# A change to a kernel

A Trainium2 kernel in Tile. Each change is traced through the code before it is run; then its result is given, and at the end why.

## The inputs

From the reference program:

~~~python
D_MODEL = 1024
BATCH = 1
SEQ = 256
DEPTH = 2
HEAD_DIM = 64
Q_BLOCK = 128
ROPE_THETA = 10000.0
NORM_EPS = 1e-6
A_HEADS = 8
A_KV_HEADS = 2
IDX_HEADS = 4
IDX_DIM = 64
DSA_TOPK = 256
B_HEADS = 8
B_KV_HEADS = 2
SWA_WINDOW = 128
C_HEADS = 8
C_KV_HEADS = 2
CMP_STRIDE = 16
CMP_LEN = 2 * CMP_STRIDE
CMP_HIDDEN = 128
SLC_BLOCK = 64
SLC_TOPN = 16
NSA_WINDOW = 512
D_HEADS = 8
Q_LORA = 256
KV_LORA = 128
NOPE_DIM = 64
ROPE_DIM = 32
V_DIM = 64
N_EVEN = (DEPTH + 1) // 2
N_ODD = DEPTH // 2
AB_SPLITS = (A_HEADS * HEAD_DIM, A_KV_HEADS * HEAD_DIM, A_KV_HEADS * HEAD_DIM, IDX_HEADS * IDX_DIM, IDX_DIM, IDX_HEADS, A_HEADS * HEAD_DIM, B_HEADS * HEAD_DIM, B_KV_HEADS * HEAD_DIM, B_KV_HEADS * HEAD_DIM, B_HEADS * HEAD_DIM)
AB_COLS = sum(AB_SPLITS)
AB_WIDTH = (A_HEADS + B_HEADS) * HEAD_DIM
CD_SPLITS = (C_HEADS * HEAD_DIM,) + (C_KV_HEADS * HEAD_DIM,) * 6 + (C_HEADS * 3, C_HEADS * HEAD_DIM, Q_LORA, KV_LORA, ROPE_DIM, D_HEADS * V_DIM)
DEPTH_2 = 1
N_MOD = 6
def setup_inputs(seed=0):
    out = dict(first_inputs(seed))
    for name, value in second_inputs(seed + 1).items():
        if name != "x":
            out[name + "_2"] = value
    return out
def setup_inputs(seed=0):
    import zlib
    import numpy as np
    out = dict(_drawn_inputs(seed))
    spreads = {}
    factors = {'a_qk_norm': 8.0,
     'a_kidx_norm': 3.982,
     'b_qk_norm': 8.0,
     'b_sinks': 64.0,
     'cd_norm': 4.69,
     'c_q_norm': 8.0,
     'c_k_norm': 8.0,
     'c_cmp_pe': 4.367,
     'd_q_lat_norm': 8.0,
     'd_kv_lat_norm': 7.853,
     'd_nope_norm': 8.0,
     'd_rope_norm': 8.0,
     'norm1_g_2': 40.739,
     'lambda_q1_2': 8.0,
     'lambda_k1_2': 8.0,
     'lambda_q2_2': 3.318,
     'lambda_k2_2': 8.0,
     'subln_g_2': 200.0,
     'pool_scale_2': 4.389,
     'norm2_g_2': 24.718,
     'b_router_group_2': 44.443,
     'b_router_expert_2': 48.363,
     'final_g_2': 25.505}
    for name, (base, spread) in spreads.items():
        noise = np.random.default_rng([zlib.crc32(name.encode()), seed]).standard_normal(out[name].shape)
        drawn = base * np.exp(spread * noise) if base else spread * noise
        out[name] = jnp.asarray(drawn.astype(out[name].dtype))
    for name, factor in factors.items():
        out[name] = (out[name] * factor).astype(out[name].dtype)
    return out
~~~

## The kernel

This version passes the check below. Parts that the changes do not touch are left out, as marked.

~~~python
from contextlib import ExitStack
import numpy as np
import concourse.bass as bass
import concourse.bacc as bacc
import concourse.tile as tile
from concourse import mybir
import concourse._compat as _compat
def _quiet(msg, *args, **kwargs):
    pass
_compat.warn_once_per_call_stack = _quiet
try:
    _compat.log.warn_once_per_call_stack = _quiet
# ... lines 13 to 20 left out
BF = mybir.dt.bfloat16
I32 = mybir.dt.int32
AF = mybir.ActivationFunctionType
OP = mybir.AluOpType
X = mybir.AxisListType.X
PSUM = bass.MemoryType.PSUM
S, D, T = 256, 1024, 2
# ... lines 28 to 33 left out
        self.at, self.n = {}, 0
    def add(self, name, n):
        self.at[name] = (self.n, n)
# ... lines 37 to 77 left out
W_OFF = {}
_o = 0
for _n, _k, _c in W_PLAN:
    W_OFF[_n] = (_o, _k, _c)
# ... lines 82 to 103 left out
def constants():
    f = np.float32
    c, m3 = np.zeros((128, CST.n), f), np.zeros((128, MSK.n), f)
    def put(name, a):
        F, to = (CST, c) if name in CST.at else (MSK, m3)
        o, n = F.at[name]
        to[:, o:o + n] = np.asarray(a, f).reshape(128, n)
# ... lines 111 to 147 left out
        left = w // 2
# ... lines 149 to 152 left out
    pm = pool.transpose(2, 0, 1).reshape(T, 128, 4, S).transpose(1, 2, 0, 3)
    return c, m3, np.ascontiguousarray(pm.reshape(128, -1))
def pack(a):
    f = np.float32
    g = {k: np.asarray(v) for k, v in a.items()}
    w = np.empty((W_TOTAL,), f)
    def put(name, m):
        o, k, n = W_OFF[name]
        w[o:o + 128 * k * n].reshape(128, k * n)[:] = m
    def ktile(m):
# ... lines 163 to 169 stand in the diff
            put(f"{nm}{i}", ktile(src[:, 512 * i:512 * i + 512]))
    put("cmp", np.concatenate([ktile(g["c_cmp_w1"][0, i]) for i in range(2)], 1))
    uq = g["d_w_uq"][0].reshape(256, 8, 96)
    uq = np.concatenate([uq[:, :, :64].reshape(256, 512), uq[:, :, 64:].reshape(256, 256)], 1)
    ukv = g["d_w_ukv"][0].reshape(128, 8, 128)
    ukv = np.concatenate([ukv[:, :, :64].reshape(128, 512), ukv[:, :, 64:].reshape(128, 512)], 1)
    put("lat", np.concatenate([ktile(uq), ukv], 1))
# ... lines 177 to 179 left out
    rows2 = np.concatenate([
# ... lines 181 to 192 left out
    assert cols.shape[1] == COLS.n
    gu = np.stack([g["w_gate_2"][0], g["w_up_2"][0]], 2)
    gu = gu.reshape(NE, 2, 4, 128, 1024).transpose(0, 1, 3, 2, 4).reshape(NE, 2, 128, 4096)
    dn = g["w_down_2"][0].reshape(NE, 4, 128, 1024).transpose(0, 2, 1, 3).reshape(NE, 128, 4096)
    cst, msk, pool = constants()
    out = dict(x=g["x"][0], wpre=w, rows=rows, rows2=rows2, rows3=rows3, cols=cols, cst=cst, msk=msk, poolm=pool, gu=gu, dn=dn,
# ... lines 199 to 220 stand in the diff
            rings.extend([es.enter_context(tc.tile_pool(name=name, bufs=n, side="right"))] * n)
    pools = {}
    wst = ExitStack()
    stop = (dbg or {}).get("stop")
    def dram(ap, off, dims):
        return bass.AP(tensor=ap.tensor, offset=ap.offset + off, ap=dims)
# ... lines 227 to 233 left out
        return v
    def al(tag, shape, dt=F32):
        pool, bufs = (pools["w"], BUFS_W) if tag in BUFS_W else (pools["sb"], pools["bufs"])
        t_ = pool.tile([128, SIZES[tag]], dt, name=tag, tag=tag, bufs=bufs[tag])
        return shaped(t_, shape)
    def pp(shape, tag="m"):
# ... lines 240 to 246 stand in the diff
    nc.scalar.dma_start(cst[:, :128], io["cst"][:, :128])
    nc.sync.dma_start(xt[0], io["x"][:128, :])
    warm = cp.tile([128, 1], F32, name="warm")
    V.memset(warm, 0.0)
    A.activation(warm, warm, AF.Exp)
    nc.scalar.dma_start(cols, io["cols"])
# ... lines 253 to 261 left out
    def K(name):
        return fld(cols, COLS, name)
    def R(name):
        return fld(rows, ROWS, name)
    ident = C("ident")
# ... lines 267 to 282 left out
    def stored(name, a, b):
        o, k, n = W_OFF[name]
        w = al("raw", [128, b - a])
        nc.sync.dma_start(w, dram(io["wpre"], o + a, [[k * n, 128], [1, b - a]]))
        return w
    halves = {}
    def split(w, shape):
        wh, wl = al("wh", shape, F32R), al("wl", shape, F32R)
        A.activation(wh, w, AF.Copy)
        halves[0] = halves.get(0, 0) + 1
        (G if halves[0] % 3 == 0 else V).tensor_tensor(wl, w, wh.bitcast(F32), OP.subtract)
        return wh, wl
    def accumulate(ps, pairs, name, q, start, stop):
# ... lines 296 to 299 left out
        wh, wl = split(w.rearrange("p (k n) -> p k n", k=2), [128, 2, n])
        for part, p in zip(pairs, ps):
            for j in range(2):
                xh, xl = part(q + j)
# ... lines 304 to 306 left out
    def project2(pairs, name, tag="m"):
        _, kk, n = W_OFF[name]
        ps = [pp([128, n], tag) for _ in pairs]
        for q in range(0, kk, 2):
            accumulate(ps, pairs, name, q, q == 0, q == kk - 2)
        return ps
    pools["w"] = wst.enter_context(tc.tile_pool(name="weights", bufs=1))
    first = {}
    for q in range(0, 8, 2):
# ... lines 316 to 322 stand in the diff
        nc.scalar.dma_start(mk, io["msk"])
        for dst, src in ((identb, ident), (caus, fld(mk, MSK, "caus")), (uppr, fld(mk, MSK, "upper")),
# ... lines 325 to 330 stand in the diff
        return ap[:, :, None].to_broadcast([ap.shape[0], ap.shape[1], n])
    def bm(ap, n):
        return ap[:, None, :].to_broadcast([ap.shape[0], n, ap.shape[1]])
    def open_pools(bufs, phase):
        st = ExitStack()
        pools["sb"] = st.enter_context(tc.tile_pool(name=f"work{phase}", bufs=1))
        pools["bufs"] = bufs
        return st
    psx = ExitStack()
    def open_psum(bufs, phase):
        pools["ps"] = psx.enter_context(tc.tile_pool(name=f"ps{phase}", bufs=2, space=PSUM))
        pools["psb"] = bufs
    adx = ExitStack()
    adp = adx.enter_context(tc.tile_pool(name="adps", bufs=1, space=PSUM))
    open_psum(PS_BUFS, 12)
    pre = open_pools(BUFS_12, 12)
    def rsq(src, n, scale, eps=EPS, out_=None, tag="s"):
        v, h, q = small(n, tag), small(n, tag), small(n, tag)
        y = small(n, tag) if out_ is None else out_
        V.tensor_scalar(v, src, scale, eps, op0=OP.mult, op1=OP.add)
# ... lines 351 to 358 stand in the diff
        junk = (mt("yb", [128, D], bufs=2) if "tr" not in pools["bufs"] else al("tr", [128, 512]).bitcast(BF))
        ss = small(1)
        V.scalar_tensor_tensor(junk, x, 1.0, x, op0=OP.mult, op1=OP.mult, accum_out=ss)
        return rsq(ss, 1, 1.0 / D, out_=out_)
    def transposes(srcs, evac, tag="m"):
        for i in range(0, len(srcs), 4):
            grp = srcs[i:i + 4]
            p = pp([grp[0].shape[1], len(grp), 128], tag)
            for q, s_ in enumerate(grp):
                PE.transpose(p[:, q, :], s_, ident)
# ... lines 369 to 389 stand in the diff
        if g is None:
            return cs, sn
        c = al("tab", [128, 2, w])
        G.tensor_tensor(c[:, 0], cs, g, OP.mult)
        G.tensor_tensor(c[:, 1, :half], sn[:, :half], g[:, half:], OP.mult)
        G.tensor_tensor(c[:, 1, half:], sn[:, half:], g[:, :half], OP.mult)
        return c[:, 0], c[:, 1]
    def rope_terms(z, groups, half, tag="tr"):
        nh = z.shape[1]
# ... lines 399 to 409 left out
    def heads(ap, n):
        return ap.rearrange("p (h d) -> p h d", h=n)
    def head_norm(z, p, rstd, nh, dim):
        sq = al("tr", [128, nh, dim])
        A.activation(sq, p, AF.Square, scale=rstd)
        ss = small(nh)
# ... lines 416 to 428 stand in the diff
        def ev(i, m, p):
            A.activation(qT[:, i:i + m, :], p, AF.Copy)
        transposes(blocks(q), ev)
        return qT
    def kbd_of(kds):
        res = []
        hm = C("hm")
        for i in range(0, len(kds), 2):
            m = min(2, len(kds) - i)
            kb = al("kbd", [128, m, 256])
            k4 = kb.rearrange("p m (a b) -> p m a b", a=2)
            def ev(_, n, p):
                V.tensor_tensor(k4, p[:, :, None, :].to_broadcast([128, m, 2, 128]),
                                hm[:, None, :, None].to_broadcast([128, m, 2, 128]), OP.mult)
            transposes(kds[i:i + m], ev)
# ... lines 444 to 470 stand in the diff
            for j in range(2):
                PE.transpose(p[:, kt, j, :], P[:, j, kt * 128:(kt + 1) * 128], ident)
        evacs[0] += 1
        if evacs[0] % 2:
# ... lines 475 to 488 stand in the diff
                m = mask(kt)
# ... lines 490 to 496 stand in the diff
            if i < len(items):
                next(items[i])
            if i >= depth:
# ... lines 500 to 526 stand in the diff
                if n == 1:
                    for t in range(T):
                        use(t, i, acc[i][t])
    def add_to_x(t, i, p):
        o = xt[t][:, i * 512:(i + 1) * 512]
        V.tensor_tensor(o, p, o, OP.add)
# ... lines 533 to 539 stand in the diff
                for t in range(T):
                    plan[i - 1][1](t, ps[t])
            ps = nxt
    def scaled(ap, n, f):
        evacs[1] += 1
        g = cp.tile([128, n], F32, name=f"scaled{evacs[1]}")
        later.append(lambda: V.tensor_scalar(g, ap, f, None, op0=OP.mult))
        return g
    aq_g, ak_g = scaled(R("aqk")[:, :64], 64, 0.125), R("aqk")[:, 64:]
# ... lines 549 to 561 stand in the diff
            tab = rope_tab(g, t, 32, "cos", "sin")
            z = al("tr", [128, 512])
            A.activation(z, p, AF.Copy, scale=s["rstd"])
            z3 = heads(z, 8)
            head_norm(z3, heads(p, 8), s["rstd"], 8, 64)
            t1, t2 = rope_terms(z3, [(0, 8, tab)], 32)
            V.tensor_tensor(z3, t1, t2, OP.add)
            s[nm] = qT_of(z)
        return post
    def ab0_post(t, p):
        s = AB[t]
        rstd = s["rstd"]
# ... lines 574 to 576 left out
        A.activation(z, p, AF.Copy, scale=rstd)
# ... lines 578 to 586 left out
    def ab2_post(t, p):
        s = AB[t]
        rstd = s["rstd"]
        tkb = rope_tab(bk_g, t, 32, "cos", "sin")
        z = al("tr", [128, 128])
        A.activation(z, p[:, :128], AF.Copy, scale=rstd)
        for nm, o in (("va", 128), ("vb", 256)):
            s[nm] = v_tile(2, "v", heads(p[:, o:o + 128], 2), rstd)
        z3 = heads(z, 2)
# ... lines 596 to 605 stand in the diff
        nk = 128 * nkt
        acc = al("acc", [128, nk])
        for p_ in range(2):
            sc = pp([128, 2, nk])
            for kt in range(nkt):
# ... lines 611 to 623 left out
        for i in range(8):
            V.max(m8, acc)
            V.match_replace(acc, m8, acc, -3.0e38)
            if i % 4 == 3:
                yield
        sel = pools["sb"].tile([128, 256], BF, name="sel", tag="sel", bufs=2)[:, :nk]
        V.tensor_scalar(sel, acc, -2.0e38, NEG, op0=OP.is_ge, op1=OP.mult)
        if t == 0:
            V.tensor_tensor(sel, sel, caus, OP.min)
# ... lines 633 to 646 stand in the diff
    mla = float(np.float32(96 ** -0.5))
    qn_g = scaled(R("nope")[:, :64], 64, mla)
    qr_g = scaled(R("rope")[:, :32], 32, mla)
    def cd1_post(t, p):
        s = CD[t]
        rstd = s["rstd"]
# ... lines 653 to 670 left out
    def cd3_post(t, p):
        s = CD[t]
        for nm, o in (("vs", 0), ("vw", 128)):
            s[nm] = v_tile(2, "v", heads(p[:, o:o + 128], 2), s["rstd"])
        s["g"] = s["keep"][:, 8:32]
        A.activation(s["g"], p[:, 256:280], AF.Tanh, scale=s["half"])
# ... lines 677 to 684 stand in the diff
        zl = al("tr", [128, 416])
        A.activation(zl, p, AF.Copy, scale=rstd)
        sq = al("tr", [128, 416])
        A.activation(sq, p, AF.Square, scale=rstd)
        ss = small(3)
        parts = ((0, 256), (256, 384), (384, 416))
# ... lines 691 to 698 left out
            V.tensor_tensor(lT, p_, b3(K("lat"), 128), OP.mult)
# ... lines 700 to 704 left out
    def latent_keys(t):
# ... lines 706 to 709 left out
        s["vm"] = v_tile(8, "vm", heads(pv_, 8), 1.0)
# ... lines 711 to 714 left out
        ss = small(8)
        V.tensor_reduce(ss, sq1, axis=X, op=OP.add)
# ... lines 717 to 724 left out
        yield
        transposes([km[:, i, :] for i in range(8)], evk)
        yield
    def latent_queries(t):
        s = CD[t]
# ... lines 730 to 738 stand in the diff
        A.activation(zr, heads(pr, 8), AF.Copy)
        sq1, sq2 = al("tr", [128, 8, 64]), al("tr", [128, 8, 32])
        A.activation(sq1, heads(pn, 8), AF.Square)
        A.activation(sq2, heads(pr, 8), AF.Square)
        ss = small(16)
# ... lines 744 to 759 left out
    cmp = {}
    def cmp_keys():
        nb = 15
        w2 = K("cw2")
        for c in range(2):
            fl = al("fl", [128, 16, 2 * nb])
            fl4 = fl.rearrange("p i (g n) -> p i g n", g=2)
            src = ktc[:, 2 * c:2 * c + 2, :].rearrange("p g (n i two) -> p i g n two", i=8, two=2)
# ... lines 768 to 777 left out
            zh, th = al("c5", [128, 2, nb]), al("c5", [128, 2, nb])
# ... lines 779 to 786 left out
            pr = pp([128, 64], "z")
            PE.matmul(pr, hs.rearrange("p h n -> p (h n)"), w2[:, 64 * c:64 * c + 64], start=True, stop=True)
            if c == 0:
# ... lines 790 to 792 left out
                ss = small(1, "sz")
# ... lines 794 to 796 left out
                tab = rope_tab(R("ck")[:, :64], 0, 32, "ccos", "csin")
# ... lines 798 to 806 left out
    def cd_compressed(t):
        s = CD[t]
        sc = pp([128, 128], "z")
        for p_ in range(4):
# ... lines 811 to 815 left out
        V.tensor_reduce(mx, w, axis=X, op=OP.max)
        V.tensor_scalar(mx, mx, -1.0e29, None, op0=OP.max)
        V.tensor_tensor(w, w, b3(mx, 16), OP.subtract)
        A.activation(w, w, AF.Exp)
        sm, rc = small(8, "sz"), small(8, "sz")
        V.tensor_reduce(sm, w, axis=X, op=OP.add)
# ... lines 822 to 861 stand in the diff
                for kt in range(t + 1):
                    o = sc[:, j, kt * 128:(kt + 1) * 128]
                    PE.matmul(o, s["qmT"][h // 4][:96, h % 4, :], CD[kt]["kmT"][h // 4][:96, h % 4, :],
# ... lines 865 to 871 stand in the diff
        for i, g in enumerate(gs):
            pb = pp([128, 512])
            PE.matmul(pb, ident[:, 32 * g:32 * g + 1].to_broadcast([128, 128]), ms, start=True, stop=True)
            A.activation(dst[:, 512 * i:512 * i + 512], pb, AF.Copy)
    cb = cp.tile([128, 8, 32], F32, name="cb")
    modT = cp.tile([128, 3, 4, 4], F32, name="modT")
    def modulation_start():
        ch, th, sc_ = (cp.tile([128, 8], F32, name=f"c{i}") for i in range(3))
        V.tensor_scalar(ch, K("c"), 0.5, None, op0=OP.mult)
        A.activation(th, ch, AF.Tanh)
        V.scalar_tensor_tensor(sc_, th, 1.0, ch, op0=OP.add, op1=OP.mult)
        V.tensor_copy(cb, b3(sc_, 32))
        G.memset(msg, 0.0)
    def modulation(part):
# ... lines 886 to 888 left out
        p = shaped(adp.tile([128, 512], F32, name="ada", tag="ada"), [128, 512])
        for g in range(4):
            o, _, n = W_OFF[f"ada{4 * part + g}"]
# ... lines 892 to 899 left out
        p = shaped(adp.tile([128, 512], F32, name="ada", tag="ada"), [128, 4, 128])
# ... lines 901 to 911 left out
    SB = [{}, {}]
    lam = cp.tile([128, 1], F32, name="lam")
    def lam_calc():
        pr = al("tr", [128, 2, 64])
        rows2 = al("rows2", [128, ROWS2.n])
# ... lines 917 to 921 left out
        V.tensor_reduce(sm, pr, axis=X, op=OP.add)
# ... lines 923 to 925 left out
    def modulated(t, gcol, hcol, xn, hT):
        r = row_rstd(xt[t])
        V.tensor_scalar(xn, xt[t], r, None, op0=OP.mult)
        def ev(i, n, p):
            for j in range(n):
                k = i + j
                if j % 2:
                    A.activation(hT[:, k, :], p[:, j, :], AF.Identity, bias=hcol[:, k:k + 1], scale=gcol[:, k:k + 1])
                else:
                    V.tensor_scalar(hT[:, k, :], p[:, j, :], gcol[:, k:k + 1], hcol[:, k:k + 1], op0=OP.mult, op1=OP.add)
        transposes(blocks(xn), ev)
    def rot_post(nm, scale):
        def post(t, p):
            s = SB[t]
            cs, sn = C("cosp")[:, 8 * t:8 * t + 8], C("sinp")[:, 8 * t:8 * t + 8]
            c4, s4 = (v[:, None, None, :].to_broadcast([128, 8, 2, 8]) for v in (cs, sn))
            z = al("tr", [128, 512])
            A.activation(z, p, AF.Copy, scale=scale)
            z3 = heads(z, 8)
            a, b = al("tr", [128, 8, 2, 8]), al("tr", [128, 8, 2, 8])
            z4 = z3[:, :, :16].rearrange("p h (a d) -> p h a d", a=2)
            V.tensor_tensor(a, z4, c4, OP.mult)
            V.tensor_tensor(b, z4, s4, OP.mult)
            V.tensor_tensor(z3[:, :, :8], a[:, :, 0], b[:, :, 1], OP.subtract)
            V.tensor_tensor(z3[:, :, 8:16], a[:, :, 1], b[:, :, 0], OP.add)
            if nm == "qT":
                s["qT"] = qT_of(z)
            else:
# ... lines 954 to 979 stand in the diff
        for g in range(4):
            pm_ = al("pm", [128, 2, 256])
            nc.scalar.dma_start(pm_.rearrange("p a b -> p (a b)"), io["poolm"][:, 512 * g:512 * g + 512])
            pd = pp([128, 256], "z")
            for kt in range(T):
# ... lines 985 to 987 left out
            po = pp([128, 256], "z")
# ... lines 989 to 994 left out
    def sb_pair(t, h):
        s = SB[t]
        ds_ = small(2)
        sc = pp([128, 2, 256])
        for kt in range(T):
            PE.matmul(sc[:, :, kt * 128:(kt + 1) * 128], s["qT"][:, h, :], SB[kt]["kb"][h], start=True, stop=True)
        nm = small(2)
        V.tensor_reduce(nm, sc, axis=X, op=OP.max, negate=True)
        P = al("P", [128, 2, 256])
# ... lines 1004 to 1006 left out
        rc = small(2)
# ... lines 1008 to 1011 left out
        PT = al("PT", [128, 2, 128])
        p = pp([128, 2, 128])
        for kt in range(T):
            PE.transpose(p[:, kt, :], P[:, 0, kt * 128:(kt + 1) * 128], ident)
        A.activation(PT, p, AF.Copy)
        po = s["po"]
# ... lines 1018 to 1024 stand in the diff
        A.activation(sq, po, AF.Square)
        ss = small(4)
        V.tensor_reduce(ss, sq, axis=X, op=OP.add)
        r = rsq(ss, 4, 1.0 / 128)
        V.tensor_scalar(r, r, 1.0 - (0.8 - 0.6), None, op0=OP.mult)
# ... lines 1030 to 1044 stand in the diff
            for g in list(gens):
                if next(g, "end") == "end":
                    gens.remove(g)
    def seq(*gens):
        for g in gens:
            yield from g
    def finish_debug():
        for t in range(T):
            nc.sync.dma_start(out[t * 128:(t + 1) * 128, :], xt[t])
        pre.close()
        wst.close()
# ... lines 1056 to 1127 stand in the diff
    run(staged([sb_pair(t, h) for t in range(T) for h in range(4)]), pooling())
    at(16)
    gate1.append(al("gate", [128, D]))
# ... lines 1131 to 1137 stand in the diff
    pre.close()
    wst.close()
    psx.close()
    adx.close()
    add_ring("ring_c", ring_c)
    for _ in range(ring_c):
        expert_load()
    mo = open_pools(BUFS_M, 4)
    mb = pools["sb"]
# ... lines 1147 to 1153 left out
        def tile(shape, dt, name, tag, bufs):
            turn[0] += 1
            return mp.tile(shape, dt, name=name, tag=("gu", "ga", "pm", "pd")[turn[0] % 4])
    pools["ps"], pools["psb"] = MoePs, {"m": 1}
    def mt(name, shape, dt=F32, bufs=1):
        return mb.tile(shape, dt, name=name, bufs=bufs)
# ... lines 1160 to 1170 left out
    def first_max(v, n):
        m, q, qm, oh = small(1), small(n), small(1), small(n)
        V.tensor_reduce(m, v, axis=X, op=OP.max)
        V.scalar_tensor_tensor(q, v, m, C("prio")[:, :n], op0=OP.is_equal, op1=OP.mult)
        V.tensor_reduce(qm, q, axis=X, op=OP.max)
        V.tensor_scalar(oh, q, qm, None, op0=OP.is_equal)
# ... lines 1177 to 1194 left out
        V.tensor_reduce(em, ei, axis=X, op=OP.max, negate=True)
        A.activation(ee, ei, AF.Exp, bias=em, accum_out=esum)
        V.reciprocal(er, esum)
        V.tensor_scalar(ee, ee, er, None, op0=OP.mult)
# ... lines 1199 to 1208 left out
        V.tensor_scalar(wv, o1, w1, None, op0=OP.mult)
        V.scalar_tensor_tensor(wv, o2, w2, wv, op0=OP.mult, op1=OP.add)
# ... lines 1211 to 1217 left out
        pr = pp([128, 32])
# ... lines 1219 to 1223 left out
        V.scalar_tensor_tensor(OV[t], RK[t], float(cap), a, op0=OP.is_ge, op1=OP.mult, accum_out=ovs[:, t:t + 1])
        V.scalar_tensor_tensor(RK[t], OV[t], 4000.0, RK[t], op0=OP.mult, op1=OP.add)
# ... lines 1226 to 1233 left out
    PE.matmul(pc, ones, ovb, start=True, stop=True)
# ... lines 1235 to 1259 left out
        pm = bank("pm", [128, 512])
# ... lines 1261 to 1269 left out
        xs = xe[:, :, 32 * (e % 4):32 * (e % 4) + 32]
# ... lines 1271 to 1274 left out
        th = mt("eth", [128, 128], bufs=2)
# ... lines 1276 to 1279 left out
        pd = bank("pd", [128, 512])
# ... lines 1281 to 1300 left out
        ss = small(1)
        A.activation(jk, fx, AF.Square, accum_out=ss)
# ... lines 1303 to 1365 left out
_INS = ["x", "wpre", "rows", "rows2", "rows3", "cols", "cst", "msk", "poolm", "gu", "dn", "badar", "fg", "wpool", "wr"]
# ... lines 1367 to 1370 left out
    io = {k: nc.dram_tensor(k, arrays[k].shape, F32, kind="ExternalInput").ap() for k in _INS}
# ... lines 1372 to 1376 left out
~~~

## The check

Each version is built for the chip and then run in the instruction-level simulator with its race detector on. The run must end, and the outputs must be finite and agree with the reference within bounds. A version can fail by a data race, a semaphore race, a deadlock, NaN or inf, wrong values, a read of memory that it has not written, or a refusal by the build. The simulator fills memory that was never written with NaN and refuses most reads of bytes that still belong to an earlier tile. Tile gives a tile its slot at its first write; tiles of one tag take their slots in the order in which the code first writes them, while other ready work may be reordered; a deadlock over slots is found when the kernel is built.

## Change 1, to the kernel above

~~~diff
--- before.py
+++ after.py
@@ -163,7 +163,10 @@
         return m.reshape(m.shape[0] // 128, 128, m.shape[1]).transpose(1, 0, 2).reshape(128, -1)
     for nm, src, plan in (("ab", g["ab_w_in"][0], AB_PLAN), ("cd", g["cd_w_in"][0], CD_PLAN)):
         for i, c in enumerate(plan):
-            put(f"{nm}{i}", ktile(np.concatenate([src[:, x:y] for x, y in c], 1)))
+            m = ktile(np.concatenate([src[:, x:y] for x, y in c], 1))
+            if i > 3:
+                m = m.reshape(128, 8, 4, 128).transpose(0, 2, 1, 3).reshape(128, -1)
+            put(f"{nm}{i}", m)
     for nm, src, n in (("abo", g["ab_w_out"][0], 2), ("cdo", g["cd_w_out"][0], 2), ("ada", g["w_ada_2"][0], 12),
                        ("in", g["w_in_2"][0], 4), ("out", g["w_out_2"][0], 2)):
         for i in range(n):
@@ -199,22 +202,21 @@
                badar=g["b_ada_2"][0].reshape(12, 512), wpool=wp, wr=wr)
     out["fg"] = g["final_g_2"].reshape(1, D)
     return {k: np.ascontiguousarray(v) for k, v in out.items()}
-SIZES = dict(q2=512, zg=512, kbd=512, v=130, vm=520, ktc=1024, mix=512, xT=512, P=512, PT=512, tr=512,
-             tab=128, qm=768, lT=384, vcb=512, kcb=128, c5=128, c2=128, fl=480, keep=32, s=16, sz=16, acc=256, xn=1024, pT=1024,
-             gate=1024, wsm=512, rows2=384, pm=512, pd=256, ada=512, adat=512, zt=512, raw=1024, wh=1024, wl=1024)
-BUFS_W = dict(raw=5, wh=3, wl=3, ada=4, adat=1)
-BUFS_12 = dict(q2=6, zg=4, kbd=8, v=5, vm=2, ktc=1, mix=4, xT=12, P=3, PT=3, tr=6, tab=6, qm=2, lT=2, vcb=1, kcb=1,
-               c5=5, c2=2, fl=1, keep=4, s=40, sz=12, acc=1, zt=1)
-BUFS_3 = dict(q2=2, zg=4, kbd=4, xT=12, P=4, PT=3, tr=6, keep=4, s=40, xn=1, pT=2, gate=1, wsm=1, pm=2, pd=2, rows2=1)
+SIZES = dict(q2=512, zg=1024, kbd=512, v=128, vm=512, ktc=1024, xT=1024, P=512, PT=512, tr=512, rb=256, lat=1024,
+             tab=128, qm=768, lT=384, vcb=512, kcb=128, c5=128, fl=480, keep=32, s=16, sz=16, acc=256, xn=1024, pT=1024,
+             gate=1024, wsm=512, rows2=384, pm=512, pd=256, ada=512, adat=512, zt=256, vu=512, raw=1024, wh=1024, wl=1024)
+BUFS_W = dict(raw=5, wh=3, wl=3, ada=3, adat=1)
+BUFS_12 = dict(q2=6, zg=2, kbd=8, v=5, vm=2, ktc=1, xT=6, P=3, PT=3, tr=6, rb=1, lat=2, tab=6, qm=2, lT=2, vcb=1, kcb=1,
+               c5=5, fl=1, keep=4, s=40, sz=12, acc=1, zt=4)
+BUFS_3 = dict(q2=2, vu=4, kbd=4, xT=6, P=4, PT=3, tr=6, keep=4, s=40, xn=1, pT=2, gate=1, wsm=1, pm=2, pd=2, rows2=1)
 BUFS_M = dict(s=40)
-PS_BUFS = dict(m=5, z=2)
-PS_BUFS_3 = dict(m=4, z=1, po=2)
+PS_BUFS = dict(m=4, z=1, po=2)
 def program(tc, io, out, dbg=None, cap=CAP, ring_b=2, ring_c=5):
     nc = tc.nc
     es = ExitStack()
     V, A, G, PE = nc.vector, nc.scalar, nc.gpsimd, nc.tensor
     cp = es.enter_context(tc.tile_pool(name="const", bufs=1))
-    xp = es.enter_context(tc.tile_pool(name="resid", bufs=1))
+    xres = es.enter_context(tc.tile_pool(name="resid", bufs=1))
     rings = []
     def add_ring(name, n):
         if n:
@@ -240,7 +242,7 @@
         return shaped(pools["ps"].tile([128, 512], F32, name=tag, tag=tag, bufs=pools["psb"][tag]), shape)
     def small(n, tag="s"):
         return al(tag, [128, n])
-    xt = [xp.tile([128, D], F32, name=f"x{t}") for t in range(T)]
+    xt = [xres.tile([128, D], F32, name=f"x{t}") for t in range(T)]
     cst = cp.tile([128, CST.n], F32, name="cst")
     cols = cp.tile([128, COLS.n], F32, name="cols")
     rows = cp.tile([128, ROWS.n], F32, name="rows")
@@ -316,7 +318,8 @@
         n = W_OFF["ab0"][2]
         first["ab0", q] = stored("ab0", q * n, q * n + 2 * n)
     load_rest()
-    identb, caus, uppr, ltri, ones = (cp.tile([128, 128], BF, name=nm) for nm in ("identb", "caus", "uppr", "ltri", "ones"))
+    identb, caus, uppr, ltri, ones, zerob = (cp.tile([128, 128], BF, name=nm)
+                                             for nm in ("identb", "caus", "uppr", "ltri", "ones", "zerob"))
     later = []
     def constants_on_chip():
         mk = al("tr", [128, MSK.n])
@@ -325,6 +328,7 @@
                          (ltri, fld(mk, MSK, "ltri"))):
             V.tensor_copy(dst, src)
         V.memset(ones, 1.0)
+        V.memset(zerob, 0.0)
         for f in later:
             f()
     def b3(ap, n):
@@ -351,8 +355,11 @@
         V.tensor_scalar(h, src, -0.5 * scale, -0.5 * eps, op0=OP.mult, op1=OP.add)
         V.tensor_scalar(y.bitcast(I32), v.bitcast(I32), -0.5, MAGIC, op0=OP.mult, op1=OP.add)
         for _ in range(3):
-            V.tensor_tensor(q, y, y, OP.mult)
-            V.tensor_tensor(q, q, h, OP.mult)
+            if n == 1:
+                V.tensor_scalar(q, y, y, h, op0=OP.mult, op1=OP.mult)
+            else:
+                V.tensor_tensor(q, y, y, OP.mult)
+                V.tensor_tensor(q, q, h, OP.mult)
             V.scalar_tensor_tensor(y, q, 1.5, y, op0=OP.add, op1=OP.mult)
         return y
     def row_rstd(x, out_=None):
@@ -369,21 +376,26 @@
             evac(i, len(grp), p)
     def blocks(ap):
         return [ap[:, i * 128:(i + 1) * 128] for i in range(ap.shape[1] // 128)]
-    def put_pair(pair, y, eng=None):
-        h, l = al("xT", [128, 4, 128], F32R), al("xT", [128, 4, 128], F32R)
+    def put_pair(pair, t, y, eng=None):
+        h, l = pair[0][:, :, t, :], pair[1][:, :, t, :]
         A.activation(h, y, AF.Copy)
         (eng or V).tensor_tensor(l, y, h.bitcast(F32), OP.subtract)
-        pair.append((h, l))
-    def of(pair):
-        return lambda k: tuple(v[:, k % 4, :] for v in pair[k // 4])
-    def x_transposed(t, gain):
-        pair = []
-        def ev(i, n, p):
-            y = al("tr", [128, n, 128])
-            V.tensor_tensor(y, p, b3(gain[:, i:i + n], 128), OP.mult)
-            put_pair(pair, y, G if i else V)
-        transposes(blocks(xt[t]), ev)
-        return pair
+    def new_pair():
+        return al("xT", [128, 4, T, 128], F32R), al("xT", [128, 4, T, 128], F32R)
+    def of(pairs, t):
+        return lambda k: tuple(v[:, k % 4, t, :] for v in pairs[k // 4])
+    def both(pairs):
+        return lambda k: tuple(v[:, k % 4].rearrange("p t n -> p (t n)") for v in pairs[k // 4])
+    def x_transposed(gain):
+        pairs = [new_pair(), new_pair()]
+        for i in range(2):
+            for t in range(T):
+                def ev(_, n, p):
+                    y = al("tr", [128, 4, 128])
+                    V.tensor_tensor(y, p, b3(gain[:, 4 * i:4 * i + 4], 128), OP.mult)
+                    put_pair(pairs[i], t, y, G if t else V)
+                transposes(blocks(xt[t][:, 512 * i:512 * i + 512]), ev)
+        return pairs
     def rope_tab(g, t, half, cosn, sinn):
         w = 2 * half
         cs, sn = C(cosn)[:, t * w:(t + 1) * w], C(sinn)[:, t * w:(t + 1) * w]
@@ -416,13 +428,6 @@
         V.tensor_reduce(ss, sq, axis=X, op=OP.add)
         r = rsq(ss, nh, 1.0 / dim)
         V.tensor_tensor(z, z, b3(r, dim), OP.mult)
-    def silu_half(p, half):
-        zg = al("zg", [128, 512])
-        A.activation(zg, p, AF.Copy, scale=half)
-        th = al("zt", [128, 512])
-        A.activation(th, p, AF.Tanh, scale=half)
-        V.scalar_tensor_tensor(zg, th, 1.0, zg, op0=OP.add, op1=OP.mult)
-        return zg
     def qT_of(q):
         n = q.shape[1] // 128
         qT = al("q2", [128, n, 128])
@@ -444,27 +449,33 @@
             res += [k4[:, j] for j in range(m)]
         return res
     def v_tile(nh, tag, p, scale):
-        v = al(tag, [128, nh, 65])
-        G.memset(v[:, :, 64:65], 1.0)
-        A.activation(v[:, :, :64], p, AF.Copy, scale=scale)
+        v = al(tag, [128, nh, 64])
+        A.activation(v, p, AF.Copy, scale=scale)
         return v
-    def softmax_pair(t, pair, score, vv, finish, sink=None):
+    def softmax_pair(t, pair, score, vv, acc, first=True, last=True, sink=None, gate=None):
         nkt = t + 1
         nk = 128 * nkt
         sc = pp([128, 2, nk])
         score(pair, sc)
-        nm = small(2)
+        nm, ss = small(2), small(2)
         V.tensor_reduce(nm, sc, axis=X, op=OP.max, negate=True)
-        es_ = None
         if sink is not None:
             V.tensor_tensor(nm, nm, sink[1][:, 2 * pair:2 * pair + 2], OP.min)
+        P = al("P", [128, 2, nk])
+        for j in range(2):
+            A.activation(P[:, j, :], sc[:, j, :], AF.Exp, bias=nm[:, j:j + 1], accum_out=ss[:, j:j + 1])
+        if sink is not None:
             es_ = small(2)
             V.tensor_tensor(es_, nm, sink[0][:, 2 * pair:2 * pair + 2], OP.add)
             A.activation(es_, es_, AF.Exp)
-        P = al("P", [128, 2, nk])
+            V.tensor_tensor(ss, ss, es_, OP.add)
+        yield
+        rs = small(2)
+        V.reciprocal(rs, ss)
+        if gate is not None:
+            V.tensor_tensor(rs, rs, gate(pair), OP.mult)
         for j in range(2):
-            A.activation(P[:, j, :], sc[:, j, :], AF.Exp, bias=nm[:, j:j + 1])
-        yield
+            V.tensor_scalar(P[:, j, :], P[:, j, :], rs[:, j:j + 1], None, op0=OP.mult)
         PT = al("PT", [128, nkt, 2, 128])
         p = pp([128, nkt, 2, 128])
         for kt in range(nkt):
@@ -475,14 +486,14 @@
             A.activation(PT, p, AF.Copy)
         else:
             V.tensor_copy(PT, p)
-        po = pp([128, 2, 65])
-        for j in range(2):
-            for kt in range(nkt):
-                PE.matmul(po[:, j, :], PT[:, kt, j, :], vv(2 * pair + j, kt), start=(kt == 0), stop=(kt == nkt - 1))
-        finish(pair, po, es_)
+        for kt in range(nkt):
+            for j in range(2):
+                PE.matmul(acc[64 * j:64 * j + 64, pair, :], vv(2 * pair + j, kt), PT[:, kt, j, :],
+                          start=(first and kt == 0), stop=(last and kt == nkt - 1), tile_position=(0, 64 * j),
+                          skip_group_check=True)
         yield
     evacs = [0, 0]
-    def gqa(t, qT, kb, vv, mask, finish, sink=None):
+    def gqa(t, qT, kb, vv, mask, acc, first=True, last=True, sink=None, gate=None):
         def score(pair, sc):
             for kt in range(t + 1):
                 o = sc[:, :, kt * 128:(kt + 1) * 128]
@@ -490,7 +501,7 @@
                 PE.matmul(o, qT()[:, pair, :], kb(pair // 2, kt), start=True, stop=(m is None))
                 if m is not None:
                     PE.matmul(o, identb, bm(m, 2), start=False, stop=True)
-        return [softmax_pair(t, p_, score, vv, finish, sink) for p_ in range(4)]
+        return [softmax_pair(t, p_, score, vv, acc, first, last, sink, gate) for p_ in range(4)]
     def staged(items, depth=2):
         items = list(items)
         for i in range(len(items) + depth):
@@ -500,27 +511,17 @@
                 for _ in items[i - depth]:
                     pass
             yield
-    def gated(m, zg):
-        G.tensor_tensor(m, m, zg, OP.mult)
-        return m
-    def norm_finish(mix):
-        def fin(pair, po, es_):
-            rs = small(2)
-            if es_ is not None:
-                V.tensor_tensor(es_, es_, po[:, :, 64], OP.add)
-                V.reciprocal(rs, es_)
-            else:
-                V.reciprocal(rs, po[:, :, 64])
-            V.tensor_tensor(heads(mix[:, pair * 128:(pair + 1) * 128], 2), po[:, :, :64], b3(rs, 64), OP.mult)
-        return fin
-    def mix_transposed(m, tag="m"):
-        pair = []
-        transposes(blocks(m), lambda i, n, p: put_pair(pair, p), tag)
-        return lambda k: tuple(v[:, k % 4, :] for v in pair[0])
+    def finish(accs, zg):
+        pair = new_pair()
+        for t in range(T):
+            y = al("tr", [128, 4, 128])
+            V.tensor_tensor(y, accs[t], zg[:, :, t, :], OP.mult)
+            put_pair(pair, t, y, G if t else V)
+        return pair
     def out_proj(parts, wn, order, use, tags):
         acc = [[pp([128, 512], tags[i]) for _ in range(T)] for i in range(2)]
         for n, half in enumerate(order):
-            ops = [parts[half](t) for t in range(T)]
+            ops = [(lambda k, t=t: tuple(v[:, k % 4, t, :] for v in parts[half])) for t in range(T)]
             for i in range(2):
                 for k in (4 * half, 4 * half + 2):
                     accumulate(acc[i], ops, f"{wn}{i}", k, n == 0 and k % 4 == 0, n == 1 and k % 4 == 2)
@@ -533,7 +534,7 @@
     def chunks(pairs, plan, between=lambda: None):
         ps = None
         for i in range(len(plan) + 1):
-            nxt = project2(pairs, plan[i][0]) if i < len(plan) else None
+            nxt = project2(pairs, plan[i][0], "m" if i % 2 else "po") if i < len(plan) else None
             if i == 0:
                 between()
             if ps is not None:
@@ -549,13 +550,20 @@
     bq_g, bk_g = scaled(R("bqk")[:, :64], 64, 0.125), R("bqk")[:, 64:]
     nsink = scaled(R("sinks"), 8, -1.0)
     AB = [{}, {}]
-    def start_layer(s, t, gain):
-        s["keep"] = al("keep", [128, 32])
-        s["rstd"], s["half"] = s["keep"][:, 0:1], s["keep"][:, 1:2]
-        s["xT"] = of(x_transposed(t, gain))
-    def start_norm(s, t):
-        row_rstd(xt[t], out_=s["rstd"])
-        V.tensor_scalar(s["half"], s["rstd"], 0.5, None, op0=OP.mult)
+    def start_norm(S_):
+        for t in range(T):
+            s = S_[t]
+            s["keep"] = al("keep", [128, 32])
+            s["rstd"], s["half"] = s["keep"][:, 0:1], s["keep"][:, 1:2]
+            row_rstd(xt[t], out_=s["rstd"])
+            V.tensor_scalar(s["half"], s["rstd"], 0.5, None, op0=OP.mult)
+    def half_rows(S_):
+        p = pp([128, T, 128], "z")
+        for t in range(T):
+            PE.matmul(p[:, t, :], S_[t]["half"].to_broadcast([128, 128]), ident, start=True, stop=True)
+        rb = al("rb", [128, 256])
+        V.tensor_copy(rb, p.rearrange("p t n -> p (t n)"))
+        return rb
     def q_post(S_, nm, g):
         def post(t, p):
             s = S_[t]
@@ -596,10 +604,23 @@
         head_norm(z3, heads(p[:, :128], 2), rstd, 2, 64)
         t1, t2 = rope_terms(z3, [(0, 2, tkb)], 32)
         s["kb0"], s["kb1"] = kbd_of(twice(t1, t2, 0, 2))
-    def z_chunk(S_, nm, wn):
-        ps = project2([S_[t]["xT"] for t in range(T)], wn, "z")
-        for t in range(T):
-            S_[t][nm] = silu_half(ps[t], S_[t]["half"])
+    def z_chunk(pairs, rb, wn):
+        zg = al("zg", [128, 4, T, 128])
+        xs = both(pairs)
+        for c in range(4):
+            w = stored(wn, 1024 * c, 1024 * c + 1024)
+            wh, wl = split(w.rearrange("p (k n) -> p k n", k=8), [128, 8, 128])
+            p = pp([128, 256], "z")
+            for k in range(8):
+                xh, xl = xs(k)
+                PE.matmul(p, wh[:, k, :], xh, start=(k == 0), stop=False)
+                PE.matmul(p, wh[:, k, :], xl, start=False, stop=False)
+                PE.matmul(p, wl[:, k, :], xh, start=False, stop=(k == 7))
+            u, th = al("zt", [128, 256]), al("zt", [128, 256])
+            V.tensor_tensor(u, p, rb, OP.mult)
+            A.activation(th, u, AF.Tanh)
+            V.scalar_tensor_tensor(zg[:, c].rearrange("p t n -> p (t n)"), th, 1.0, u, op0=OP.add, op1=OP.mult)
+        return zg
     def ab_select(t):
         s = AB[t]
         nkt = t + 1
@@ -633,14 +654,14 @@
         s["sel"] = sel
     def ab_b(t):
         s = AB[t]
-        s["mb"] = al("mix", [128, 512])
+        s["ob"] = pp([128, 4, 128], "po")
         return gqa(t, lambda: s["qbT"], lambda g, kt: AB[kt][f"kb{g}"], lambda h, kt: AB[kt]["vb"][:, h // 4, :],
-                       lambda kt: caus if kt == t else uppr, norm_finish(s["mb"]), sink=(R("sinks"), nsink))
+                   lambda kt: caus if kt == t else uppr, s["ob"], sink=(R("sinks"), nsink))
     def ab_a(t):
         s = AB[t]
-        s["ma"] = al("mix", [128, 512])
+        s["oa"] = pp([128, 4, 128], "po")
         return gqa(t, lambda: s["qaT"], lambda g, kt: AB[kt][f"ka{g}"], lambda h, kt: AB[kt]["va"][:, h // 4, :],
-                       lambda kt: s["sel"][:, kt * 128:(kt + 1) * 128], norm_finish(s["ma"]))
+                   lambda kt: s["sel"][:, kt * 128:(kt + 1) * 128], s["oa"])
     CD = [{}, {}]
     ktc = al("ktc", [128, 4, 256])
     cq_g = scaled(R("cq"), 64, 0.125)
@@ -677,8 +698,10 @@
         V.tensor_scalar(s["g"], s["g"], 0.5, 0.5, op0=OP.mult, op1=OP.add)
     lat = {}
     def lat_weights():
-        lat["q"] = [stored("lat", 768 * k, 768 * k + 768) for k in range(2)]
-        lat["kv"] = stored("lat", 1536, 2560)
+        o, _, n = W_OFF["lat"]
+        for nm, a, b in (("kv", 1536, 2560), ("q0", 0, 768), ("q1", 768, 1536)):
+            lat[nm] = al("lat", [128, b - a])
+            nc.sync.dma_start(lat[nm], dram(io["wpre"], o + a, [[n, 128], [1, b - a]]))
     def cd0_post(t, p):
         s = CD[t]
         rstd = s["rstd"]
@@ -730,9 +753,9 @@
         tabq = rope_tab(qr_g, t, 16, "cos32", "sin32")
         pn, pr = pp([128, 512]), pp([128, 256])
         for k in range(2):
-            PE.matmul(pn, s["lT"][:, k, :], lat["q"][k][:, :512], start=(k == 0), stop=(k == 1))
+            PE.matmul(pn, s["lT"][:, k, :], lat[f"q{k}"][:, :512], start=(k == 0), stop=(k == 1))
         for k in range(2):
-            PE.matmul(pr, s["lT"][:, k, :], lat["q"][k][:, 512:], start=(k == 0), stop=(k == 1))
+            PE.matmul(pr, s["lT"][:, k, :], lat[f"q{k}"][:, 512:], start=(k == 0), stop=(k == 1))
         qm = al("qm", [128, 8, 96])
         zr = al("tr", [128, 8, 32])
         A.activation(qm[:, :, :64], heads(pn, 8), AF.Copy)
@@ -822,40 +845,29 @@
         V.tensor_scalar(sm, sm, 1e-30, None, op0=OP.max)
         V.reciprocal(rc, sm)
         V.tensor_tensor(rc, rc, s["g"].rearrange("p (h j) -> p h j", j=3)[:, :, 0], OP.mult)
+        V.tensor_tensor(w, w, b3(rc, 16), OP.mult)
         pt = pp([128, 128], "z")
         PE.transpose(pt, wf, ident)
         wT = al("c5", [128, 128])
         V.tensor_copy(wT, pt)
-        po = pp([128, 512], "z")
-        PE.matmul(po, wT, cmp["v"].rearrange("p h d -> p (h d)"), start=True, stop=True)
-        tmp = al("zt", [128, 8, 64])
-        V.tensor_tensor(tmp, heads(po, 8), b3(rc, 64), OP.mult)
-        G.tensor_tensor(s["mc"], s["mc"], tmp.rearrange("p a b -> p (a b)"), OP.add)
+        vc = cmp["v"].rearrange("p h d -> p (h d)")
+        for p_ in range(4):
+            PE.matmul(s["oc"][:, p_, :], vc[:, 128 * p_:128 * p_ + 128], wT, start=False, stop=True, skip_group_check=True)
     def cd_sw(t):
         s = CD[t]
-        mix = s["mc"] = al("mix", [128, 512])
-        def add_branch(j):
-            def fin(pair, po, es_):
-                rs = small(2)
-                V.reciprocal(rs, po[:, :, 64])
-                V.tensor_tensor(rs, rs, s["g"].rearrange("p (h j) -> p h j", j=3)[:, 2 * pair:2 * pair + 2, j], OP.mult)
-                m = mix[:, pair * 128:(pair + 1) * 128]
-                if j == 1:
-                    V.tensor_tensor(heads(m, 2), po[:, :, :64], b3(rs, 64), OP.mult)
-                    return
-                tmp = al("c2", [128, 2, 64])
-                V.tensor_tensor(tmp, po[:, :, :64], b3(rs, 64), OP.mult)
-                G.tensor_tensor(m, m, tmp.rearrange("p a b -> p (a b)"), OP.add)
-            return fin
+        s["oc"] = pp([128, 4, 128], "po")
+        PE.matmul(s["oc"], zerob, bm(identb, 4), start=True, stop=True)
+        def gate(j):
+            return lambda pair: s["g"].rearrange("p (h j) -> p h j", j=3)[:, 2 * pair:2 * pair + 2, j]
         cmask = lambda kt: caus if kt == t else None
         a = gqa(t, lambda: s["qT"], lambda g, kt: CD[kt][f"ks{g}"], lambda h, kt: CD[kt]["vs"][:, h // 4, :], cmask,
-                add_branch(1))
+                s["oc"], False, False, gate=gate(1))
         b = gqa(t, lambda: s["qT"], lambda g, kt: CD[kt][f"kw{g}"], lambda h, kt: CD[kt]["vw"][:, h // 4, :], cmask,
-                add_branch(2))
+                s["oc"], False, False, gate=gate(2))
         return a + b
     def cd_mla(t):
         s = CD[t]
-        s["md"] = al("mix", [128, 512])
+        s["od"] = pp([128, 4, 128], "po")
         def score(pair, sc):
             for j in range(2):
                 h = 2 * pair + j
@@ -865,7 +877,7 @@
                               start=True, stop=(kt < t))
                     if kt == t:
                         PE.matmul(o, identb, caus, start=False, stop=True)
-        return [softmax_pair(t, p_, score, lambda h, kt: CD[kt]["vm"][:, h, :], norm_finish(s["md"])) for p_ in range(4)]
+        return [softmax_pair(t, p_, score, lambda h, kt: CD[kt]["vm"][:, h, :], s["od"]) for p_ in range(4)]
     G1, H1, G2, H2 = (cp.tile([128, 8], F32, name=f"mod{i}") for i in range(4))
     msg = cp.tile([128, 512], F32, name="msg")
     def row_broadcast(dst, ms, gs):
@@ -954,26 +966,27 @@
                 s["kb"] = kbd_of(blocks(z))
         return post
     def v_post(t, p):
-        SB[t]["v"] = al("zg", [128, 4, 128])
+        SB[t]["v"] = al("vu", [128, 4, 128])
         A.activation(SB[t]["v"], heads(p, 4), AF.Copy)
     def u_post(t, p):
-        SB[t]["u"] = al("zg", [128, 512])
+        SB[t]["u"] = al("vu", [128, 512])
         A.activation(SB[t]["u"], p, AF.Copy)
-    def sb_start(t):
-        pair = []
-        xn = al("xn", [128, D])
-        V.tensor_scalar(xn, xt[t], row_rstd(xt[t]), None, op0=OP.mult)
-        def ev(i, n, p):
-            y = al("tr", [128, n, 128])
-            V.tensor_tensor(y, p, b3(G1[:, i:i + n], 128), OP.mult)
-            V.tensor_tensor(y, y, b3(H1[:, i:i + n], 128), OP.add)
-            put_pair(pair, y, G if i else V)
-        transposes(blocks(xn), ev)
-        SB[t]["h"] = of(pair)
+    def sb_start():
+        pairs = [new_pair(), new_pair()]
+        for t in range(T):
+            xn = al("xn", [128, D])
+            V.tensor_scalar(xn, xt[t], row_rstd(xt[t]), None, op0=OP.mult)
+            def ev(i, n, p):
+                y = al("tr", [128, n, 128])
+                V.tensor_tensor(y, p, b3(G1[:, i:i + n], 128), OP.mult)
+                V.tensor_tensor(y, y, b3(H1[:, i:i + n], 128), OP.add)
+                put_pair(pairs[i // 4], t, y, G if i else V)
+            transposes(blocks(xn), ev)
+        return pairs
     pTs = []
     def pooling():
-        pT = al("pT", [128, 4, 256], F32R), al("pT", [128, 4, 256], F32R)
-        pTs.append(pT)
+        pTs.append((al("pT", [128, 4, T, 128], F32R), al("pT", [128, 4, T, 128], F32R)))
+        pT = [v.rearrange("p k t n -> p k (t n)") for v in pTs[0]]
         psc = K("psc")
         wp = al("wsm", [128, 512])
         nc.scalar.dma_start(wp, io["wpool"])
@@ -1018,7 +1031,7 @@
         for kt in range(T):
             PE.matmul(po[:, h, :], PT[:, kt, :], SB[kt]["v"][:, h, :], start=(kt == 0), stop=(kt == 1))
         yield
-    def sb_norm(t):
+    def sb_norm(t, aT):
         s = SB[t]
         po = s["po"]
         sq = al("tr", [128, 4, 128])
@@ -1030,15 +1043,13 @@
         ao = al("tr", [128, 4, 128])
         V.tensor_tensor(ao, po, b3(r, 128), OP.mult)
         V.tensor_tensor(ao, ao, bm(lat["subln"], 4), OP.mult)
-        return mix_transposed(ao.rearrange("p a b -> p (a b)"), "z")
+        transposes(blocks(ao.rearrange("p a b -> p (a b)")), lambda i, n, p: put_pair(aT, t, p, V), "z")
     gate1 = []
     def sb_add(t, i, p):
         o = xt[t][:, i * 512:(i + 1) * 512]
         tmp = al("tr", [128, 512])
         V.tensor_tensor(tmp, p, gate1[0][:, i * 512:(i + 1) * 512], OP.mult)
         V.tensor_tensor(o, o, tmp, OP.add)
-    def pooled(t):
-        return lambda k: tuple(v[:, k - 4, t * 128:(t + 1) * 128] for v in pTs[0])
     def run(*gens):
         gens = list(gens)
         while gens:
@@ -1056,72 +1067,66 @@
         psx.close()
         adx.close()
         es.close()
-    def mixed(S_, m, z):
-        return lambda t: mix_transposed(gated(S_[t][m], S_[t][z]))
     def at(level):
         tc.cur_priority = base + level * 20000
     base = tc.cur_priority
     at(0)
-    for t in range(T):
-        start_layer(AB[t], t, K("abn"))
-    def norms(S_):
-        for t in range(T):
-            start_norm(S_[t], t)
+    xp = x_transposed(K("abn"))
     def first_norms():
-        norms(AB)
+        start_norm(AB)
         constants_on_chip()
-    xs = [s["xT"] for s in AB]
-    chunks(xs, [("ab0", ab0_post), ("ab2", ab2_post), ("ab3", q_post(AB, "qbT", bq_g)), ("ab1", q_post(AB, "qaT", aq_g))],
+    chunks([of(xp, t) for t in range(T)], [("ab0", ab0_post), ("ab2", ab2_post), ("ab3", q_post(AB, "qbT", bq_g)), ("ab1", q_post(AB, "qaT", aq_g))],
            first_norms)
     modulation_start()
     at(1)
     run(staged(ab_b(0) + ab_b(1)), seq(ab_select(0), ab_select(1)))
+    at(2)
+    rb = half_rows(AB)
+    half_b = finish([s["ob"] for s in AB], z_chunk(xp, rb, "ab5"))
+    at(1)
     run(staged(ab_a(0) + ab_a(1)))
+    at(2)
+    half_a = finish([s["oa"] for s in AB], z_chunk(xp, rb, "ab4"))
     at(3)
     modulation(0)
-    at(4)
-    z_chunk(AB, "zb", "ab5")
-    z_chunk(AB, "za", "ab4")
     at(5)
-    out_proj([mixed(AB, "ma", "za"), mixed(AB, "mb", "zb")], "abo", (1, 0), add_to_x, "zm")
+    out_proj([half_a, half_b], "abo", (1, 0), add_to_x, "mm")
     if stop == "x1":
         return finish_debug()
     at(6)
-    for t in range(T):
-        start_layer(CD[t], t, K("cdn"))
-    xs = [s["xT"] for s in CD]
-    chunks(xs, [("cd1", cd1_post), ("cd0", cd0_post), ("cd3", cd3_post), ("cd2", q_post(CD, "qT", cq_g))],
-           lambda: norms(CD))
+    xp = x_transposed(K("cdn"))
+    chunks([of(xp, t) for t in range(T)],
+           [("cd1", cd1_post), ("cd0", cd0_post), ("cd3", cd3_post), ("cd2", q_post(CD, "qT", cq_g))],
+           lambda: start_norm(CD))
     at(7)
     lat_weights()
     cmp_keys()
-    run(staged(cd_sw(0) + cd_sw(1)), seq(*(f(t) for t in range(T) for f in (latent_keys, latent_queries))))
+    run(staged(cd_sw(0) + cd_sw(1)), seq(*(f(t) for f in (latent_keys, latent_queries) for t in range(T))))
     for t in range(T):
         cd_compressed(t)
+    at(9)
+    rb = half_rows(CD)
+    half_c = finish([s["oc"] for s in CD], z_chunk(xp, rb, "cd4"))
     at(8)
     run(staged(cd_mla(0) + cd_mla(1)))
     at(9)
+    half_d = finish([s["od"] for s in CD], z_chunk(xp, rb, "cd5"))
+    at(10)
     modulation(1)
-    at(10)
-    z_chunk(CD, "zc", "cd4")
-    z_chunk(CD, "zd", "cd5")
     at(11)
-    out_proj([mixed(CD, "mc", "zc"), mixed(CD, "md", "zd")], "cdo", (0, 1), add_to_x, "zm")
+    out_proj([half_c, half_d], "cdo", (0, 1), add_to_x, "mm")
     if stop == "x2":
         return finish_debug()
     pre.close()
-    psx.close()
     add_ring("ring_b", ring_b)
-    open_psum(PS_BUFS_3, 3)
     pre = open_pools(BUFS_3, 3)
     at(13)
     for _ in range(0 if stop else ring_b):
         expert_load()
     at(14)
-    for t in range(T):
-        sb_start(t)
-    hs = [s["h"] for s in SB]
-    chunks(hs, [("in1", rot_post("kb", 1.0)), ("in0", rot_post("qT", 0.125)), ("in2", v_post), ("in3", u_post)], lam_calc)
+    xp = sb_start()
+    chunks([of(xp, t) for t in range(T)],
+           [("in1", rot_post("kb", 1.0)), ("in0", rot_post("qT", 0.125)), ("in2", v_post), ("in3", u_post)], lam_calc)
     at(15)
     for t in range(T):
         SB[t]["po"] = pp([128, 4, 128], "po")
@@ -1131,7 +1136,10 @@
     row_broadcast(gate1[0], msg, (0, 1))
     modulation(2)
     at(17)
-    out_proj([sb_norm, pooled], "out", (1, 0), sb_add, "mm")
+    aT = new_pair()
+    for t in range(T):
+        sb_norm(t, aT)
+    out_proj([aT, pTs[0]], "out", (1, 0), sb_add, "mm")
     if stop == "x3":
         return finish_debug()
     at(18)
~~~

### Trace

1. Hunks in order.
 - `pack`: chunks with i > 3 get the layout (c, k, n).
 - Pool tables: `mix` and `c2` go; `rb`, `lat`, `vu` come. `xT` is 6 of 1024, `zg` 2 of 1024, `zt` 4 of 256, `ada` 3. PSUM is m=4, z=1, po=2 in phases 12 and 3.
 - `xp` the pool becomes `xres`; `zerob` is added.
 - `rsq` takes a pointer-scalar form for n == 1.
 - Pairs hold both row tiles; `v_tile` loses its ones column.
 - `softmax_pair` normalises P and accumulates transposed into a shared bank.
 - `finish`, `out_proj`, `chunks`, `start_norm`, `half_rows` and `z_chunk` are new or altered.
 - `lat_weights` uses tag `lat`; `cd_compressed` accumulates into `oc`; `sb_*` and the main order follow.

2. Weight layout. `m.reshape(128, 8, 4, 128).transpose(0, 2, 1, 3)` puts output block c at 1024c as eight k blocks of 128. `stored(wn, 1024 * c, 1024 * c + 1024)` with a row pitch of 4096 reads exactly that for c = 0 and c = 3 (3072..4096). The chunks with i > 3 that are read, ab4, ab5, cd4 and cd5, all go through `z_chunk`. Consistent.

3. `z_chunk` product. The stationary operand is `wh[:, k, :]` [128,128] and the moving one `xh` [128,256], so p[col, token] fills 1 KiB of one bank. Start is at k=0, stop at k=7 on the last of 24 matmuls. `rb`: `half.to_broadcast` against `ident` gives out[m, n] = half[n], which suits a layout with tokens on the free axis. u = x/2 and u(1+tanh u) is silu. `zg[:, c]` is [128, T, 128], fully written over c=0..3 before `finish` reads it.

4. PSUM space: 4+1+2 = 7 banks plus `adp` 1 = 8. Does any user need two z tiles at once? `half_rows`, `z_chunk` and the visible part of `cd_compressed` read each before the next is written (`sc` yields w, then `pt`). Part of `cmp_keys` is left out; its visible tail shows `pr` after the hidden activation, and nothing printed holds two.

5. po slots. `chunks` takes two po at i=0 and two at i=2; the posts of chunk 0 run at i=1, those of chunk 2 at i=3. Then `ob` t=0,1 take both. `oa` first writes need `finish` of b, which is coded earlier and needs z, raw, wh, zt, tr, xT and rb, none held by `ab_a`. The priorities 1 and 2 are inverted there, but the slot order stays that of the code, and `ab_a` stalls only at its accumulation. The same shape holds for `oc` and `od`. No cycle.

6. m slots. `out_proj` with "mm" takes all four. Its operands are finished pairs, and `accumulate` only loads and splits weights as printed, so no fifth m is requested before a release. In `chunks`, two are held by the projection and two turn over for transposes.

7. xT slots. `x_transposed` writes four tiles, half_b two: six. half_a calls `new_pair` inside `finish`, after its argument `z_chunk` was traced, so the last readers of xp precede its first write. CD: xp 4, half_c 2, then half_d after cd5 reads xp. Phase 3: pairs 4 plus aT 2. First-write order h0, l0, h1, l1 matches in `sb_start` as well.

8. `lat` has two slots for kv, q0, q1. q1's DMA must wait for kv's readers, `latent_keys(0)` and `(1)`. Would `latent_queries(0)` be needed first? The sequence is now keys 0, keys 1, queries 0, queries 1, so both readers of kv stand before the first reader of q1. Could q1's DMA block the sync queue ahead of other weight loads? The slot is assigned at the first write, and other ready work may pass it. The generators interleaved with it do not read q1. It closes, though this is the tightest wait.

9. Accumulation in the shared bank. For one pair at t=1: kt0 j0 start, kt0 j1 start, kt1 j0, kt1 j1. Does the j1 start clear j0's bits? By the Trainium skill's PSUM page, a first matmul clears bits for the bank but only on the quadrants it writes; j0 uses partitions 0-63 and j1 64-127. Disjoint. A later pair's start does clear bits on both, yet the earlier pair's columns are then complete. Could a later pair's start fall between kt0 and kt1? All four become ready with the one PT evacuation, since v for both kt is written earlier, and they precede in priority; MATMULs also complete in program order.

10. `oc` cannot use start per pair, since three branches add. `PE.matmul(s["oc"], zerob, bm(identb, 4), start=True...)` writes zeros on 128 partitions × 512 columns and sets the bits; everything after has start=False, so it adds. zerob is memset in `constants_on_chip`, long before. `cd_compressed` gives vc.T @ wT with w already scaled by rc and gate: [two heads × 64, tokens], matching the acc layout. All tiles are row tile 0, so the row-tile collision does not arise.

11. Softmax. `accum_out` fills each ss column, the sink term is added, reciprocal, gate, P scaled in place. The V write follows both exps by dependency. The out shape [64,128] comes from v [128,64] and PT [128,128], at tile position (0,64j), which equals the output's start partition. The ones column has no remaining printed reader.

12. Engines. `put_pair` on G gets SBUF y in `x_transposed`, `finish` and `sb_start`; `sb_norm` passes PSUM p with V. `tensor_scalar(q, y, y, h)` has two fp32 [128,1] pointer scalars: y·y·h, the same value as before.

13. SBUF, phase 12, bytes: mix -8192, c2 -1024, v about -40 to -160, vm -64, ada -2048; lat +8192, rb +1024, zt +2048, zerob +256. The net is within about 150 of the old total. The absolute total cannot be formed. Phase 3 shrinks; the expert phase gains only zerob's 256.

14. `out_proj` binds t by default and reads `half` at call time within the same trip; pTs[0] is [128,4,T,128], and half 1 with k%4 selects it. `rotated` q2, kbd and vm counts hold: both rows were already live together for mla.

15. The riskiest new accesses are the shared bank, closed by quadrant-wise clearing and the zero matmul, and q1's slot, closed by keys before queries. Left over are the hidden z users and a few hundred bytes of space. The forecast is a pass.

Verdict before the run: it passes the check (chance of passing: 80 in 100).

### Result

The version passed the check.

## Why change 1 passed

A near version was refused by the build:

~~~text
ValueError: Not enough space for pool "work12" with 135.125 kb per partition, max_allocated=0 in MemoryType.SB. There was 131.3125 kb per partition left
  Pool allocated at kernel.py:338
  line 1379, in kernel: program(tc, io, out)
  line 1370, in program: es.close()
~~~

From that version to this one:

~~~diff
--- before.py
+++ after.py
@@ -206,6 +206,6 @@
              tab=128, qm=768, lT=384, vcb=512, kcb=128, c5=128, fl=480, keep=32, s=16, sz=16, acc=256, xn=1024, pT=1024,
              gate=1024, wsm=512, rows2=384, pm=512, pd=256, ada=512, adat=512, zt=256, vu=512, raw=1024, wh=1024, wl=1024)
-BUFS_W = dict(raw=5, wh=3, wl=3, ada=4, adat=1)
-BUFS_12 = dict(q2=6, zg=2, kbd=8, v=5, vm=2, ktc=1, xT=6, P=4, PT=3, tr=6, rb=2, lat=2, tab=6, qm=2, lT=2, vcb=1, kcb=1,
+BUFS_W = dict(raw=5, wh=3, wl=3, ada=3, adat=1)
+BUFS_12 = dict(q2=6, zg=2, kbd=8, v=5, vm=2, ktc=1, xT=6, P=3, PT=3, tr=6, rb=1, lat=2, tab=6, qm=2, lT=2, vcb=1, kcb=1,
                c5=5, fl=1, keep=4, s=40, sz=12, acc=1, zt=4)
 BUFS_3 = dict(q2=2, vu=4, kbd=4, xT=6, P=4, PT=3, tr=6, keep=4, s=40, xn=1, pT=2, gate=1, wsm=1, pm=2, pd=2, rows2=1)
@@ -319,5 +319,6 @@
         first["ab0", q] = stored("ab0", q * n, q * n + 2 * n)
     load_rest()
-    identb, caus, uppr, ltri, ones = (cp.tile([128, 128], BF, name=nm) for nm in ("identb", "caus", "uppr", "ltri", "ones"))
+    identb, caus, uppr, ltri, ones, zerob = (cp.tile([128, 128], BF, name=nm)
+                                             for nm in ("identb", "caus", "uppr", "ltri", "ones", "zerob"))
     later = []
     def constants_on_chip():
@@ -328,4 +329,5 @@
             V.tensor_copy(dst, src)
         V.memset(ones, 1.0)
+        V.memset(zerob, 0.0)
         for f in later:
             f()
@@ -855,9 +857,10 @@
         s = CD[t]
         s["oc"] = pp([128, 4, 128], "po")
+        PE.matmul(s["oc"], zerob, bm(identb, 4), start=True, stop=True)
         def gate(j):
             return lambda pair: s["g"].rearrange("p (h j) -> p h j", j=3)[:, 2 * pair:2 * pair + 2, j]
         cmask = lambda kt: caus if kt == t else None
         a = gqa(t, lambda: s["qT"], lambda g, kt: CD[kt][f"ks{g}"], lambda h, kt: CD[kt]["vs"][:, h // 4, :], cmask,
-                s["oc"], True, False, gate=gate(1))
+                s["oc"], False, False, gate=gate(1))
         b = gqa(t, lambda: s["qT"], lambda g, kt: CD[kt][f"kw{g}"], lambda h, kt: CD[kt]["vw"][:, h // 4, :], cmask,
                 s["oc"], False, False, gate=gate(2))
~~~

The refusal is about space, and the decisive lines are `BUFS_W` with `ada=3` and `BUFS_12` with `P=3` and `rb=1`. The near version asked 135.125 KiB for "work12" with 131.3125 left, 3904 bytes short. One `P` slot is 2048 bytes and one `rb` slot 1024, so the request falls to 132.125 KiB. The printed tables plus the two `sel` tiles add up to exactly that: 134272 + 1024 bytes. One `ada` slot frees 2048 bytes and `zerob` takes 256, which leaves 133.0625 KiB. By this count 960 bytes remain. The figures 135.125 and 131.3125 come from the message; the others are counted from the printed tables.

The near version also had a numerical fault behind the refusal, not run. Branch `gate(1)` used `True, False`, so each pair's start at `kt == 0` cleared the bits of earlier pairs' columns in the shared bank. Branch `gate(2)`, with no start, would then overwrite their sums. The rule is the Trainium skill's PSUM page: a first matmul clears bits for the whole bank on the quadrants it writes. Here `PE.matmul(s["oc"], zerob, bm(identb, 4), start=True, stop=True)` writes zeros, sets the bits, and every later product adds. Single-branch banks such as `ob` are safe, because each pair's columns are complete before another pair's start.

On a chip. No chip run of this version is shown, and a pass in the simulator leaves that open.

The trace in hindsight. The forecast was right. Steps 9 and 10 decided the accumulation, and step 13 the space. Recounted, step 13 gives -8192 - 1024 - 40 - 64 + 8192 + 1024 + 2048 - 2048 + 256 = +152 bytes before padding, in line with "within about 150". Step 13 stopped at the net, although the pool's own request can be formed: 132.125 KiB. What was left for it could not be known without the message. Step 4 rested on left-out lines of `cmp_keys`, and step 13 on an unseen remainder. The pass settles both, and the slot order of q1 in step 8, for the build and simulator.

To carry over. When several heads or branches accumulate into one PSUM bank, check that no start falls between two additions to any column on the same quadrants. When slot counts and constants change together, add the pool request and the space left in bytes.
